# A change to a kernel

A Trainium2 kernel in Tile. Each change is traced through the code before it is run; then its result is given, and at the end why.

## The inputs

From the reference program:

~~~python
D_MODEL = 1024
BATCH = 1
SEQ = 512
DEPTH = 2
EPS = 1e-6
ROPE_THETA = 10000.0
D_FF = 2816
CONV_K = 4
BLOCK = 128
D_MIX = 2 * D_MODEL
SSD_WIDTH = D_MIX // 2
SSD_HEAD_DIM = 64
SSD_HEADS = SSD_WIDTH // SSD_HEAD_DIM
SSD_GROUPS = 2
SSD_STATE = 128
SSD_CONV_DIM = SSD_WIDTH + 2 * SSD_GROUPS * SSD_STATE
SSD_CHUNK = 128
ML_WIDTH = D_MIX - SSD_WIDTH
ML_HEADS = 4
ML_V_DIM = ML_WIDTH // ML_HEADS
ML_QK_DIM = ML_V_DIM // 2
ML_CHUNK = 128
HY_SPLITS = (SSD_WIDTH, SSD_CONV_DIM, SSD_HEADS, ML_HEADS * ML_QK_DIM, ML_HEADS * ML_QK_DIM,
             ML_WIDTH, ML_WIDTH, ML_HEADS, ML_HEADS)
HY_IN = sum(HY_SPLITS)
ATT_HEAD_DIM = 64
ATT_HEADS = D_MODEL // ATT_HEAD_DIM
IDX_HEADS = ATT_HEADS // 2
IDX_DIM = ATT_HEAD_DIM
TOPK_MAX = 256
SA_SPLITS = (ATT_HEADS * ATT_HEAD_DIM, ATT_HEAD_DIM, ATT_HEAD_DIM, IDX_HEADS * IDX_DIM, IDX_DIM, IDX_HEADS)
SA_IN = sum(SA_SPLITS)
N_EVEN = (DEPTH + 1) // 2
N_ODD = DEPTH // 2
~~~

The reference program's inputs, by name, type and shape:

~~~text
x: float32 [1, 512, 1024]
positions: int32 [1, 512]
ffn_norm: float32 [2, 2, 1024]
ffn_w_gate: float32 [2, 2, 1024, 2816]
ffn_w_up: float32 [2, 2, 1024, 2816]
ffn_w_down: float32 [2, 2, 2816, 1024]
mix_norm: float32 [2, 1024]
hy_w_in: float32 [1, 1024, 5656]
hy_conv_w: float32 [1, 4, 1536]
hy_conv_b: float32 [1, 1536]
hy_dt_bias: float32 [1, 16]
hy_a_log: float32 [1, 16]
hy_d_skip: float32 [1, 16]
hy_ssd_norm: float32 [1, 1024]
hy_igate_bias: float32 [1, 4]
hy_fgate_bias: float32 [1, 4]
hy_mlstm_norm: float32 [1, 1024]
hy_w_out: float32 [1, 2048, 1024]
sa_w_in: float32 [1, 1024, 1736]
sa_q_norm: float32 [1, 64]
sa_k_norm: float32 [1, 64]
sa_w_out: float32 [1, 1024, 1024]
~~~

## The kernel

This version passes the check below. Parts that the changes do not touch are left out, as marked.

~~~python
import math
from contextlib import ExitStack
from itertools import chain
import concourse.bass as bass
import concourse.tile as tile
from concourse import mybir
from concourse.masks import make_identity
F32 = mybir.dt.float32
F32R = mybir.dt.float32r
AF = mybir.ActivationFunctionType
ALU = mybir.AluOpType
AX = mybir.AxisListType
P = 128
T = 512
NB = T // P
D = 1024
KC = D // P
FF = 2816
EPS = 1e-6
ROPE_THETA = 10000.0
TOPK = 128
IDX_SCALE = 8 ** -0.5 * 64 ** -0.5
NOTCAUSAL, TAKEN = -3.0e38, -3.4e38
PI32 = 3.1415927410125732
ROUND = 1.5 * 2.0 ** 23
def _pieces(x, n, bits=11):
    out = []
    for _ in range(n):
        m, e = math.frexp(x)
        p = math.ldexp(round(math.ldexp(m, bits)), e - bits)
        out.append(p)
        x -= p
    return out
PERIODS = [(p, _pieces(p, 4)) for p in (2 * math.pi * 512, 2 * math.pi)]
NBIG, BIG = 15, 2056
def bigpad(s):
    n = 1
    for x in s[1:]:
        n *= x
    return (BIG // n, *s[1:])
def weave(main, filler, ratio):
    due = 0.0
    for _ in main:
        due += ratio
        while due >= 1.0:
            next(filler, None)
            due -= 1.0
    drain(filler)
def drain(steps):
    for _ in steps:
        pass
class Feat:
    def __init__(self, tiles):
        self.tiles = tiles
    def __getitem__(self, k):
        return self.tiles[k // 4][:, k % 4]
class Trunk:
    def __init__(self, tc, a, out):
        self.tc, self.nc, self.a, self.out = tc, tc.nc, a, out
    def slot(self, name, dt=F32, shape=(4, T)):
        return self.big.tile([P, *shape], dt, name=name, tag="big", padded_shape=[P, *bigpad(shape)])
    def feat(self, name, n, dt=F32):
        return Feat([self.slot(f"{name}{i}", dt) for i in range(n // 4)])
    def aux(self, name, shape):
        return self.ps_aux.tile([P, *shape], F32, name=name, tag="aux")
    def mmps(self, name, shape=(T,)):
        return self.ps_mm.tile([P, *shape], F32, name=name, tag="mm")
    def split(self, hi, lo, src, eng="act"):
        nc = self.nc
        if eng == "act":
            nc.scalar.activation(hi, src, AF.Copy)
        else:
            nc.vector.tensor_copy(hi, src)
        nc.vector.tensor_tensor(lo, src, hi.bitcast(F32), op=ALU.subtract)
    def whalf(self, raw, n, w):
        hi = self.whl.tile([P, n, w], F32R, name="whi", tag="whi", padded_shape=[P, 1024 // w, w] if 1024 % w == 0 else [P, n, 256])
        lo = self.whl.tile([P, n, w], F32R, name="wlo", tag="wlo", padded_shape=[P, 1024 // w, w] if 1024 % w == 0 else [P, n, 256])
        self.split(hi, lo, raw)
        return hi, lo
    def wraw_tile(self):
        return self.wraw.tile([P, KC, 256], F32, name="wraw", tag="wraw")
    def wload(self, src, lazy=False):
        n = src.shape[0] // P
        raw = self.wraw_tile()[:, 0:n, 0 : src.shape[1]]
        self.nc.sync.dma_start(raw, src.rearrange("(k p) n -> p k n", p=P))
        half = lambda h: self.whalf(raw[:, :, h * P : (h + 1) * P], n, P)
        return half if lazy else [half(h) for h in range(2)]
    def wcols(self, w, c0):
        return self.wload(w[:, c0 : c0 + 256])
    def mm3(self, out, l, r, start, stop):
        mm = self.nc.tensor.matmul
        mm(out, l[0], r[0], start=start, stop=False)
        mm(out, l[0], r[1], start=False, stop=False)
        mm(out, l[1], r[0], start=False, stop=stop)
    def gemm_feat(self, ps, w):
        for k in range(KC):
            self.mm3(ps, (w[0][:, k], w[1][:, k]), (self.xg[0][k], self.xg[1][k]), k == 0, k == KC - 1)
    def setup(self):
        nc, a = self.nc, self.a
        c = self.const
        self.ident = c.tile([P, P], F32, name="ident")
        make_identity(nc, self.ident)
        self.mhalf = c.tile([P, NB], F32, name="mhalf")
        nc.vector.memset(self.mhalf, -0.5)
        self.ones = c.tile([P, P], F32, name="ones")
        nc.vector.memset(self.ones, 1.0)
        self.ones1 = self.ones[:, 0:1]
        self.par = c.tile([P, P], F32, name="par")
        self.params(0, 48, ((0, 32, "ffn_norm", "l i (c p) -> (l i c) p"), (32, 48, "mix_norm", "l (c p) -> (l c) p")))
    def params(self, lo, hi, parts):
        nc = self.nc
        rows = self.tmp.tile([P, P], F32, name="prow", tag="t1")
        for r0, r1, name, form in parts:
            nc.scalar.dma_start(rows[r0 - lo : r1 - lo], self.a[name].rearrange(form, p=P))
        pt = self.aux("ptpar", (P,))
        nc.tensor.transpose(pt[:, 0 : hi - lo], rows[0 : hi - lo], self.ident[0 : hi - lo, 0 : hi - lo])
        nc.vector.tensor_copy(self.par[:, lo:hi], pt[:, 0 : hi - lo])
    def setup_hybrid(self):
        nc, a = self.nc, self.a
# ... lines 120 to 124 left out
        self.triu = c.tile([P, P], F32, name="triu")
        nc.gpsimd.affine_select(
            out=self.triu, in_=self.ones, pattern=[[1, P]], base=0, channel_multiplier=-1, compare_op=ALU.is_ge, fill=0.0
        )
        self.last = c.tile([P, P], F32, name="last")
        nc.gpsimd.affine_select(
            out=self.last, in_=self.ones, pattern=[[0, P]], base=-(P - 1), channel_multiplier=1, compare_op=ALU.is_ge,
            fill=0.0,
        )
    def gain(self, which, k):
        return self.par[:, which * KC + k : which * KC + k + 1]
    def convp(self, k, c):
        return self.par[:, 48 + k * 12 + c : 49 + k * 12 + c]
    def load_x(self, which, ahead=()):
        nc = self.nc
        xin = [self.slot(f"xin{i}", F32, (2, NB, 256)) for i in range(2)]
        first = []
        for i in range(4):
# ... lines 143 to 145 left out
            )
            if i < len(ahead):
                first.append(self.wload(ahead[i], lazy=True))
        for k in range(KC):
            pt = self.mmps("pxt")
            for b in range(NB):
                nc.tensor.transpose(
                    pt[:, b * P : (b + 1) * P],
                    xin[k // 4][:, (k // 2) % 2, b, (k % 2) * P : (k % 2 + 1) * P],
                    self.ident,
                )
            nc.vector.tensor_copy(self.xT[:, k], pt)
            if k % 2 and which is not None:
                self.prep(which, k - 1)
            if k == 1:
                first = [W(0) for W in first]
        return first
    def split_gain(self, hi, lo, src, g):
        nc = self.nc
        nc.scalar.activation(hi, src, AF.Copy, scale=g)
        nc.vector.scalar_tensor_tensor(lo, src, g, hi.bitcast(F32), op0=ALU.mult, op1=ALU.subtract)
    def prep(self, which, k):
# ... lines 168 to 170 left out
        for j in (k, k + 1):
            self.split_gain(self.xgn[0][j], self.xgn[1][j], self.xT[:, j], self.gain(which, j))
            if j == 0:
                self.ssq = self.tmp.tile([P, T], F32, name="ssq", tag="ssq", bufs=1)
                nc.scalar.activation(self.ssq, self.xT[:, j], AF.Square)
            else:
                sq = self.tmp.tile([P, T], F32, name="sq", tag="t1")
                nc.scalar.activation(sq, self.xT[:, j], AF.Square)
                nc.gpsimd.tensor_tensor(self.ssq, self.ssq, sq, op=ALU.add)
        if k == KC - 2:
            self.xg, self.pending = self.xgn, 2
    def rms_col(self, ssq, n):
        nc = self.nc
        ps = self.aux("pssq", (T,))
        for b in range(NB):
            nc.tensor.matmul(ps[:, b : b + 1], ssq[:, b * P : (b + 1) * P], self.ones1, start=True, stop=True)
        ms = self.small.tile([P, NB], F32, name="ms")
        nc.vector.tensor_scalar(ms, ps[:, 0:NB], 1.0 / n, EPS, op0=ALU.mult, op1=ALU.add)
        rcol = self.small.tile([P, NB], F32, name="rcol")
        nc.gpsimd.tensor_tensor(rcol, ms, self.mhalf, op=ALU.pow)
        return rcol
    def rows_of(self, cols, name="prow"):
        n = cols.shape[-1]
        pr = self.aux(name, (n, P))
        for b in range(n):
            self.nc.tensor.transpose(pr[:, b], cols[:, b : b + 1].to_broadcast([P, P]), self.ident)
        return pr
    def settle(self):
        nc = self.nc
        if self.pending == 2:
            self.rcol = self.rms_col(self.ssq, D)
        if self.pending == 1:
            self.rrow = self.small.tile([P, T], F32, name="rrow", tag="rrow", bufs=1)
            nc.scalar.activation(self.rrow, self.rows_of(self.rcol).rearrange("p a b -> p (a b)"), AF.Copy)
        self.pending = max(self.pending - 1, 0)
    def ffn(self, l, i, nxt, first=()):
# ... lines 207 to 210 left out
        for cp in range(nch // 2):
            c0 = cp * 256 + (P if first and not cp else 0)
            col = slice(c0, cp * 256 + 256)
            G = self.wload(wg[:, col], lazy=True)
            U = self.wload(wu[:, col], lazy=True)
            h = self.slot("hid", F32R)
            for m in range(2):
                pg, pu = self.mmps("pg"), self.mmps("pu")
                early = first and not cp
                self.gemm_feat(pg, first[0] if early and not m else G(0 if early else m))
                self.settle()
                self.gemm_feat(pu, first[1] if early and not m else U(0 if early else m))
                self.settle()
                t1 = self.tmp.tile([P, T], F32, name="t1", tag="t1")
                nc.vector.tensor_tensor(t1, pg, self.rrow, op=ALU.mult)
                nc.scalar.activation(t1, t1, AF.Silu)
                t2 = self.tmp.tile([P, T], F32, name="t2", tag="t2")
# ... lines 228 to 231 left out
        self.project(wd, hid, 0.5, nxt, ((0, 8), (8, 16), (16, 22)))
    def project(self, w, hid, scale, nxt, cuts, group=1):
        nc = self.nc
        first, last = cuts[0][0], cuts[-1][1] - 1
        for d0 in range(0, 4, group):
            dps = range(d0, d0 + group)
            po = {(dp, m): self.mmps("po") for dp in dps for m in range(2)}
            for c0, c1 in cuts:
                for dp in dps:
                    wt = self.wload(w[c0 * P : c1 * P, dp * 256 : (dp + 1) * 256], lazy=True)
                    for m in range(2):
                        hi, lo = wt(m)
                        for c in range(c0, c1):
                            self.mm3(po[dp, m], (hi[:, c - c0], lo[:, c - c0]), hid[c], c == first, c == last)
            for dp in dps:
                for m in range(2):
                    k = 2 * dp + m
                    if scale == 1.0:
                        nc.vector.tensor_tensor(self.xT[:, k], po[dp, m], self.xT[:, k], op=ALU.add)
                    else:
                        nc.vector.scalar_tensor_tensor(
                            self.xT[:, k], po[dp, m], scale, self.xT[:, k], op0=ALU.mult, op1=ALU.add
                        )
                if nxt is None:
                    self.store(dp)
                else:
                    self.prep(nxt, 2 * dp)
    def store(self, dp):
        nc = self.nc
        for b in range(0, NB, 2):
# ... lines 262 to 269 left out
            ot = self.tmp.tile([P, 2, 256], F32, name="ot", tag="t1")
# ... lines 271 to 274 left out
    def hybrid(self, nxt):
# ... lines 276 to 289 left out
        def projections():
            for t, c0, sc in ((q, Q0, 128 ** -0.5), (k, K0, 1.0)):
                for cp in range(2):
                    W = self.wload(w[:, c0 + cp * 256 : c0 + cp * 256 + 256], lazy=True)
# ... lines 294 to 329 left out
    def conv(self, w, X0, cp, xs, bc):
        nc = self.nc
        W = self.wload(w[:, X0 + cp * 256 : X0 + cp * 256 + 256], lazy=True)
        for m in range(2):
# ... lines 334 to 337 left out
            u = self.tmp.tile([P, 4 + T], F32, name="u", tag="e1")
            nc.gpsimd.memset(u[:, 0:4], 0.0)
            nc.vector.tensor_tensor(u[:, 4:], ps, self.rrow, op=ALU.mult)
            acc = self.tmp.tile([P, T], F32, name="acc", tag="e2")
# ... lines 342 to 351 left out
    def gate(self, w, Z0, xs, hid):
        nc = self.nc
        for grp in range(2):
            for cp in range(2):
                c0 = Z0 + grp * 512 + cp * 256
                W = self.wload(w[:, c0 : c0 + 256], lazy=True)
                for m in range(2):
# ... lines 359 to 361 left out
                    t1 = self.tmp.tile([P, T], F32, name="t1", tag="t1")
# ... lines 363 to 365 left out
                    if c % 4 == 0:
                        ssq = self.tmp.tile([P, T], F32, name="ssq", tag="ssq", bufs=1)
                        nc.scalar.activation(ssq, xs[c], AF.Square)
                    else:
                        sq = self.tmp.tile([P, T], F32, name="sq", tag="t2")
# ... lines 371 to 375 left out
            r = self.tmp.tile([P, T], F32, name="rgrp", tag="ssq", bufs=1)
# ... lines 377 to 383 left out
    def gemm_tok(self, w, c0, n, evac):
        pad = 512 if n > 256 else 256
        kr, kh = 2048 // pad, 1024 // pad
        ps = [self.mmps("ptok", (pad,)) for _ in range(NB)]
        for k0 in range(0, KC, kr):
            raw = self.wraw.tile([P, kr, n], F32, name="wraw", tag="wraw", padded_shape=[P, kr, pad])
            self.nc.sync.dma_start(
                raw, w[k0 * P : (k0 + kr) * P, c0 : c0 + n].rearrange("(k p) n -> p k n", p=P)
            )
            for k1 in range(0, kr, kh):
                W = self.whalf(raw[:, k1 : k1 + kh], kh, n)
                for b in range(NB):
                    tok = slice(b * P, (b + 1) * P)
                    for j in range(kh):
                        k = k0 + k1 + j
                        self.mm3(
                            ps[b][:, 0:n],
                            (self.xg[0][k][:, tok], self.xg[1][k][:, tok]),
                            (W[0][:, j], W[1][:, j]),
                            k == 0,
                            k == KC - 1,
                        )
                    if k == KC - 1:
                        evac(b, ps[b][:, 0:n])
                self.settle()
                yield
    def gates(self, w, cols, g):
# ... lines 411 to 422 left out
        gbias = self.gsm.tile([P, 24], F32, name="gbias", tag="gbias")
        nc.vector.tensor_copy(gbias, vec[:, 0, 0:24])
        nega = self.gsm.tile([P, 16], F32, name="nega", tag="nega")
        nc.scalar.activation(nega, vec[:, 0, 24:40], AF.Exp)
        nc.vector.tensor_scalar(nega, nega, -1.0, None, op0=ALU.mult)
        self.dskip = self.gsm.tile([P, KC], F32, name="dskip", tag="dskip")
        nc.vector.tensor_copy(self.dskip, vec[:, 1, 0:KC])
        W = self.whalf(raw, KC, P)
        ps = self.mmps("pgate")
# ... lines 432 to 434 left out
        t = self.tmp.tile([P, T], F32, name="gt", tag="t1")
        nc.vector.tensor_tensor(t, ps, self.rrow, op=ALU.mult)
# ... lines 437 to 439 left out
        st = lambda name, n: self.gsm.tile([P, NB, n], F32, name=name, tag=name)
        tt, ts, stt = nc.vector.tensor_tensor, nc.vector.tensor_scalar, nc.vector.scalar_tensor_tensor
# ... lines 442 to 447 left out
        nc.scalar.activation(u, u, AF.Exp, scale=-1.0)
        ts(s, u, 2.0, None, op0=ALU.add)
# ... lines 450 to 457 left out
        stt(p, y, 0.0, p, op0=ALU.max, op1=ALU.add)
# ... lines 459 to 480 left out
        pr = self.aux("pur", (P,))
        nc.tensor.transpose(pr[0:16], uu.rearrange("p a b -> p (a b)"), self.ident)
        ur = self.gsm.tile([16, 2, P], F32, name="gur", tag="gur")
# ... lines 484 to 505 left out
        nc.scalar.activation(em, em, AF.Exp, scale=-1.0)
        g.update(u=uu, ms=ms, mt=mt, aa=aa, wk=wk, em=em)
    def ssd(self, xs, bc, g):
# ... lines 509 to 520 left out
        def block(c):
# ... lines 522 to 533 left out
            cbs[c] = self.tmp.tile([P, 2, P], F32, name="cb", tag="cb")
            nc.scalar.activation(cbs[c], pcb, AF.Copy)
        def decays(c, q):
            tok, hs, n = slice(c * P, (c + 1) * P), slice(4 * q, 4 * q + 4), q // 2
            rows = self.rows_of(g["acs"][:, c, hs], "pacs")
            e = self.tmp.tile([P, 4, P], F32, name="e", tag="e1")
# ... lines 540 to 548 left out
            ce = self.tmp.tile([P, 4, P], F32, name="ce", tag="e2")
            nc.scalar.activation(ce, rows, AF.Exp)
            tt(ce, ce, bc[:, 2 + n, tok].unsqueeze(1).to_broadcast([P, 4, P]), op=ALU.mult)
            return e, ce
        def outputs(c, q, e, ce):
            tok = slice(c * P, (c + 1) * P)
            xdc = xd[c // 2][:, c % 2]
            py = self.aux("py", (2, P))
            for j in range(4):
                hd = 4 * q + j
                o = py[(hd % 2) * 64 : (hd % 2 + 1) * 64, j // 2]
                nc.tensor.matmul(o, xdc[:, hd], e[:, j], start=True, stop=(c == 0))
                if c:
                    nc.tensor.matmul(o, st[:, hd], ce[:, j], start=False, stop=True)
            for j in range(2):
                f = 2 * q + j
                nc.vector.scalar_tensor_tensor(
                    xs[f][:, tok], xs[f][:, tok], self.dskip[:, f : f + 1], py[:, j], op0=ALU.mult, op1=ALU.add
                )
        def state(c):
            xdc = xd[c // 2][:, c % 2]
            xe = self.tmp.tile([P, 16, 64], F32, name="xe", tag="xe", bufs=1)
            tt(xe, xdc, g["de"][:, c].unsqueeze(2).to_broadcast([P, 16, 64]), op=ALU.mult)
            new = st if c else self.tmp.tile([P, 16, 64], F32, name="hst", tag="hst", bufs=1)
            if c:
                tt(new, st, g["dc"][:, c].unsqueeze(2).to_broadcast([P, 16, 64]), op=ALU.mult)
            for n in range(2):
                psl = self.aux("psl", (8, 64))
                nc.tensor.matmul(psl, btok[:, c, n], xe[:, 8 * n : 8 * n + 8], start=True, stop=True)
                o = new[:, 8 * n : 8 * n + 8]
                if c:
                    tt(o, o, psl, op=ALU.add)
                else:
                    nc.vector.tensor_copy(o, psl)
            return new
        steps = [(c, q) for c in range(NB) for q in range(4)]
        block(0)
        ahead = decays(0, 0)
        for i, (c, q) in enumerate(steps):
            now = ahead
            if i + 1 < len(steps):
                if q == 3:
                    block(c + 1)
                ahead = decays(*steps[i + 1])
            yield
            outputs(c, q, *now)
            if q == 3 and c < NB - 1:
                st = state(c)
    def mlstm(self, q, k, v, og, g):
        nc = self.nc
        tt = nc.vector.tensor_tensor
        ktok = self.slot("ktok", F32, (NB, 4, P))
        st = None
        def weights(c):
            tok = slice(c * P, (c + 1) * P)
            if c < NB - 1:
                pk = self.aux("pkt", (4, P))
                for h in range(4):
                    nc.tensor.transpose(pk[:, h], k[:, h, tok], self.ident)
                tt(ktok[:, c], pk, g["wk"][:, c].unsqueeze(2).to_broadcast([P, 4, P]), op=ALU.mult)
            rows = self.rows_of(g["mt"][:, c], "pmt")
            e = self.tmp.tile([P, 4, P], F32, name="e", tag="e1")
            tt(e, g["u"][:, c].unsqueeze(2).to_broadcast([P, 4, P]), rows, op=ALU.subtract)
            nc.gpsimd.affine_select(
                out=e, in_=e, pattern=[[0, 4], [1, P]], base=0, channel_multiplier=-1, compare_op=ALU.is_ge,
                fill=-1.0e30,
            )
            nc.scalar.activation(e, e, AF.Exp)
            pS = self.aux("pS", (4, P))
            for h in range(4):
                nc.tensor.matmul(pS[:, h], k[:, h, tok], q[:, h, tok], start=True, stop=True)
            tt(e, e, pS, op=ALU.mult)
            if c == 0:
                return e, None
            qs = self.tmp.tile([P, 4, P], F32, name="qs", tag="e2")
            tt(qs, g["ms"][:, c].unsqueeze(2).to_broadcast([P, 4, P]), rows, op=ALU.subtract)
            nc.scalar.activation(qs, qs, AF.Exp)
            tt(qs, qs, q[:, :, tok], op=ALU.mult)
            return e, qs
        ahead = weights(0)
        for c in range(NB):
            e, qs = ahead
            if c < NB - 1:
                ahead = weights(c + 1)
            yield
            vc, oc = v[c // 2][:, c % 2], og[c // 2][:, c % 2]
            ev = self.gsm.tile([P, 4, 4], F32, name="gev", tag="gev", bufs=2)
            den, ss, rd, r = (ev[:, i] for i in range(4))
            for h in range(4):
                pn = self.aux("pn", (257,))
                nc.tensor.matmul(pn, e[:, h], vc[:, h], start=True, stop=(c == 0))
                if c:
                    nc.tensor.matmul(pn, qs[:, h], st[:, h], start=False, stop=True)
                nc.scalar.activation(den[:, h : h + 1], pn[:, 256:257], AF.Copy)
                sq = self.tmp.tile([P, 256], F32, name="hsq", tag="t2")
                nc.scalar.activation(sq, pn[:, 0:256], AF.Square, accum_out=ss[:, h : h + 1])
                tt(oc[:, h], oc[:, h], pn[:, 0:256], op=ALU.mult)
                if h == 1:
                    yield
            if c < NB - 1:
                new = st if c else self.tmp.tile([P, 4, 257], F32, name="cst", tag="hst", bufs=1)
                for h in range(4):
                    pc = self.aux("pc", (257,))
                    nc.tensor.matmul(pc, ktok[:, c, h], vc[:, h], start=True, stop=True)
                    if c:
                        nc.vector.scalar_tensor_tensor(
                            new[:, h], st[:, h], g["aa"][:, c, h : h + 1], pc, op0=ALU.mult, op1=ALU.add
                        )
                    else:
                        nc.vector.tensor_copy(new[:, h], pc)
                st = new
# ... lines 660 to 663 left out
            tt(r, r, rd, op=ALU.mult)
            nc.vector.tensor_scalar(r, r, 1.0 / 256, EPS, op0=ALU.mult, op1=ALU.add)
            nc.gpsimd.tensor_tensor(r, r, self.mhalf, op=ALU.pow)
            tt(r, r, rd, op=ALU.mult)
            tt(oc, oc, r.unsqueeze(2).to_broadcast([P, 4, 256]), op=ALU.mult)
    def rope_tables(self):
        nc, a = self.nc, self.a
        tab = self.slot("tab", F32, (6, NB, 64))
        s = self.slot("angs", F32, (8, NB, 32))
        pi = self.gsm.tile([P, NB], mybir.dt.int32, name="posi", tag="posi")
        nc.scalar.dma_start(pi, a["positions"].rearrange("e (b p) -> p (e b)", p=P))
        pos = self.gsm.tile([P, NB], F32, name="pos", tag="pos")
        nc.vector.tensor_copy(pos, pi)
        inv = self.gsm.tile([P, 32], F32, name="inv", tag="inv")
        for i in range(32):
            nc.gpsimd.memset(inv[:, i : i + 1], ROPE_THETA ** (-2.0 * i / 64))
        g = self.gsm.tile([P, 2, 64], F32, name="qkg", tag="qkg")
        nc.scalar.dma_start(g[:, 0], a["sa_q_norm"].partition_broadcast(P))
        nc.scalar.dma_start(g[:, 1], a["sa_k_norm"].partition_broadcast(P))
        tt, ts, stt = nc.vector.tensor_tensor, nc.vector.tensor_scalar, nc.vector.scalar_tensor_tensor
        ang, k = s[:, 0], s[:, 1]
        tt(ang, pos.unsqueeze(2).to_broadcast([P, NB, 32]), inv.unsqueeze(1).to_broadcast([P, NB, 32]), op=ALU.mult)
        for period, parts in PERIODS:
            ts(k, ang, 1.0 / period, ROUND, op0=ALU.mult, op1=ALU.add)
            ts(k, k, ROUND, None, op0=ALU.subtract)
            for c in parts:
                stt(ang, k, -c, ang, op0=ALU.mult, op1=ALU.add)
        ts(ang, ang, PI32, -PI32, op0=ALU.min, op1=ALU.max)
        ab = s[:, 2]
        stt(ab, ang, -1.0, ang, op0=ALU.mult, op1=ALU.max)
        ts(ab, ab, -1.0, PI32 / 2, op0=ALU.mult, op1=ALU.add)
        for h in range(2):
            half = slice(h * 32, h * 32 + 32)
            nc.scalar.activation(tab[:, 0, :, half], ab, AF.Sin)
            nc.scalar.activation(tab[:, 1, :, half], ang, AF.Sin)
        for i in range(2):
            for j in range(2):
                tt(tab[:, 2 + 2 * i + j], tab[:, j], g[:, i].unsqueeze(1).to_broadcast([P, NB, 64]), op=ALU.mult)
        return tab
    def rope(self, x, n, cos, sin, pool=False):
        nc = self.nc
        tt = nc.vector.tensor_tensor
        p1 = self.tmp.tile([P, n, 64], F32, name="p1", tag="xe", bufs=1)
        p2 = self.tmp.tile([P, n, 64], F32, name="p2", tag="hst", bufs=1)
        (nc.gpsimd if pool else nc.vector).tensor_tensor(p2, x, sin.unsqueeze(1).to_broadcast([P, n, 64]), op=ALU.mult)
        tt(p1, x, cos.unsqueeze(1).to_broadcast([P, n, 64]), op=ALU.mult)
        tt(x[:, :, 0:32], p1[:, :, 0:32], p2[:, :, 32:64], op=ALU.subtract)
        tt(x[:, :, 32:64], p2[:, :, 0:32], p1[:, :, 32:64], op=ALU.add)
    def attention(self, nxt):
        nc, a = self.nc, self.a
        tt, ts, stt = nc.vector.tensor_tensor, nc.vector.tensor_scalar, nc.vector.scalar_tensor_tensor
        w = a["sa_w_in"][0]
        K0, NI = 1024, 712
        V, QI, KI, WI = 64, 128, 640, 704
        tab = self.rope_tables()
        causal = self.tmp.tile([P, P], F32, name="causal", tag="cb")
        nc.gpsimd.memset(causal, 0.0)
        nc.gpsimd.affine_select(
            out=causal, in_=causal, pattern=[[-1, P]], base=0, channel_multiplier=1, compare_op=ALU.is_ge, fill=-1.0e30
        )
        mh16 = self.gsm.tile([P, 16], F32, name="mh16", tag="mh16")
        nc.gpsimd.memset(mh16, -0.5)
        pr = [self.slot("pr", F32, (2, NI)) for _ in range(2)]
        def put(b, c0, n, ps):
            nc.scalar.activation(pr[b // 2][:, b % 2, c0 : c0 + n], ps, AF.Copy, scale=self.rcol[:, b : b + 1])
        for c0, n in ((0, 512), (512, 200)):
            drain(self.gemm_tok(w, K0 + c0, n, lambda b, ps, c0=c0, n=n: put(b, c0, n, ps)))
        q = [self.slot("q", F32, (2, D)) for _ in range(2)]
        def queries():
            for h in range(2):
                yield from self.gemm_tok(w, h * 512, 512, lambda b, ps, h=h: nc.scalar.activation(
                    q[b // 2][:, b % 2, h * 512 : (h + 1) * 512], ps, AF.Copy, scale=self.rcol[:, b : b + 1]))
        kT = self.slot("kT", F32, (2, T))
        kk = self.slot("kk", F32, (NB, 2, P))
        qiT = self.slot("qiT", F32, (NB, 4, P))
        score = self.slot("score", F32, (3, T))
        mask = [causal] + [score[:, j - 1, 0 : (j + 1) * P] for j in range(1, NB)]
        kss = self.gsm.tile([P, NB], F32, name="kss", tag="kss")
        def indexer():
            for b in range(NB):
                t = pr[b // 2][:, b % 2]
                self.rope(t[:, QI : QI + 576].rearrange("p (n d) -> p n d", d=64), 9, tab[:, 0, b], tab[:, 1, b], True)
                sq = self.tmp.tile([P, 64], F32, name="ksq", tag="t1")
                nc.scalar.activation(sq, t[:, 0:64], AF.Square, accum_out=kss[:, b : b + 1])
                kn = kss[:, b : b + 1]
                ts(kn, kn, 1.0 / 64, EPS, op0=ALU.mult, op1=ALU.add)
                nc.gpsimd.tensor_tensor(kn, kn, mh16[:, 0:1], op=ALU.pow)
                ts(t[:, 0:64], t[:, 0:64], kn, None, op0=ALU.mult)
                self.rope(t[:, 0:64].rearrange("p (n d) -> p n d", d=64), 1, tab[:, 4, b], tab[:, 5, b])
                for i, c0 in ((0, 0), (1, KI)):
                    nc.gpsimd.tensor_copy(
                        kk[:, b, i].rearrange("p (r d) -> p r d", r=2),
                        t[:, c0 : c0 + 64].unsqueeze(1).to_broadcast([P, 2, 64]),
                    )
                ts(t[:, WI : WI + 8], t[:, WI : WI + 8], IDX_SCALE, None, op0=ALU.mult)
                pq = self.aux("pqi", (4, P))
                for i in range(4):
                    nc.tensor.transpose(pq[:, i], t[:, QI + i * P : QI + (i + 1) * P], self.ident)
                nc.scalar.activation(qiT[:, b], pq, AF.Copy)
                pk = self.aux("pkk", (2, P))
                for i in range(2):
                    nc.tensor.transpose(pk[:, i], kk[:, b, i], self.ident)
                nc.scalar.activation(kT[:, :, b * P : (b + 1) * P], pk, AF.Copy)
                yield
                if b == 0:
                    continue
                n, sc = (b + 1) * P, mask[b]
                for h in range(8):
                    hp = slice((h % 2) * 64, (h % 2 + 1) * 64)
                    ps = self.aux("psc", (T,))
                    nc.tensor.matmul(ps[:, 0:n], qiT[hp, b, h // 2], kT[hp, 1, 0:n], start=True, stop=True)
                    rl = self.tmp.tile([P, T], F32, name="rl", tag="e2")
                    nc.scalar.activation(rl[:, 0:n], ps[:, 0:n], AF.Relu)
                    wh = t[:, WI + h : WI + h + 1]
                    if h == 0:
                        ts(sc, rl[:, 0:n], wh, None, op0=ALU.mult)
                    else:
                        stt(sc, rl[:, 0:n], wh, sc, op0=ALU.mult, op1=ALU.add)
                    if h == 3:
                        yield
                nc.gpsimd.affine_select(
                    out=sc[:, b * P : n], in_=sc[:, b * P : n], pattern=[[-1, P]], base=0, channel_multiplier=1,
                    compare_op=ALU.is_ge, fill=NOTCAUSAL,
                )
                yield
        weave(indexer(), queries(), 0.8)
        best = [self.topk(mask[j], j) if j else iter(()) for j in range(NB)]
        drain(best[1])
        qT = [self.slot("qT", F32, (2, 8, P)) for _ in range(2)]
        qn = self.gsm.tile([P, NB, 16], F32, name="qn", tag="qn")
        o = [self.feat("oh", KC, F32R), self.feat("ol", KC, F32R)]
        def prepare(b):
            x = q[b // 2][:, b % 2]
            x3 = x.rearrange("p (n d) -> p n d", d=64)
            sq = self.tmp.tile([P, 16, 64], F32, name="qsq", tag="xe", bufs=1)
            nc.scalar.activation(sq, x3, AF.Square)
            nc.vector.tensor_reduce(qn[:, b], sq, axis=AX.X, op=ALU.add)
            ts(qn[:, b], qn[:, b], 64 * EPS, None, op0=ALU.add)
            nc.gpsimd.tensor_tensor(qn[:, b], qn[:, b], mh16, op=ALU.pow)
            self.rope(x3, 16, tab[:, 2, b], tab[:, 3, b], True)
            for h in range(2):
                pq = self.aux("pqt", (4, P))
                for i in range(4):
                    nc.tensor.transpose(pq[:, i], x[:, (4 * h + i) * P : (4 * h + i + 1) * P], self.ident)
                nc.scalar.activation(qT[b // 2][:, b % 2, 4 * h : 4 * h + 4], pq, AF.Copy)
        def weights(b, g8, par):
            n = (b + 1) * P
            hp = slice(par * 64, par * 64 + 64)
            p = self.slot("p", F32, (4, T))
            st = self.gsm.tile([P, 4, 4], F32, name="st", tag="gst", bufs=4)
            mx, nm, sm, rs = (st[:, i] for i in range(4))
            r = qn[:, b].rearrange("p (a two) -> p two a", two=2)[:, par, 4 * g8 : 4 * g8 + 4]
            for i in range(4):
                ps = self.mmps("pqk")
                nc.tensor.matmul(
                    ps[:, 0:n], qT[b // 2][hp, b % 2, 4 * g8 + i], kT[hp, 0, 0:n], start=True, stop=True
                )
                nc.vector.tensor_tensor_reduce(
                    p[:, i, 0:n], ps[:, 0:n], mask[b], scale=1.0, scalar=-3.0e38, op0=ALU.add, op1=ALU.max,
                    accum_out=mx[:, i : i + 1],
                )
            stt(nm, mx, -1.0, r, op0=ALU.mult, op1=ALU.mult)
            for i in range(4):
                nc.scalar.activation(
                    p[:, i, 0:n], p[:, i, 0:n], AF.Exp, bias=nm[:, i : i + 1], scale=r[:, i : i + 1],
                    accum_out=sm[:, i : i + 1],
                )
            nc.vector.reciprocal(rs, sm)
            for i in range(4):
                nc.gpsimd.tensor_scalar(p[:, i, 0:n], p[:, i, 0:n], rs[:, i : i + 1], 0.0, op0=ALU.mult, op1=ALU.add)
            return p
        def values(b, g8, p):
            po = self.aux("po", (4, P))
            for s in range(b + 1):
                pT = []
                for par in range(2):
                    pt = self.aux("ppt", (4, P))
                    for i in range(4):
                        nc.tensor.transpose(pt[:, i], p[par][:, i, s * P : (s + 1) * P], self.ident)
                    pT.append(self.tmp.tile([P, 4, P], F32, name="pT", tag=f"e{par + 1}"))
                    if par:
                        nc.vector.tensor_copy(pT[par], pt)
                    else:
                        nc.scalar.activation(pT[par], pt, AF.Copy)
                for par in range(2):
                    nc.tensor.matmul(
                        po[par * 64 : par * 64 + 64], pr[s // 2][:, s % 2, V : V + 64], pT[par],
                        start=(s == 0), stop=(s == b),
                    )
            tok = slice(b * P, (b + 1) * P)
            oh, ol = (x.tiles[g8][:, :, tok] for x in o)
            nc.scalar.activation(oh, po, AF.Copy)
            tt(ol, po, oh.bitcast(F32), op=ALU.subtract)
        def heads():
            steps = [(b, g8) for b in range(NB) for g8 in range(2)]
            prepare(0)
            prepare(1)
            ahead = [weights(*steps[0], par) for par in range(2)]
            for i, (b, g8) in enumerate(steps):
                p, ahead = ahead, []
                for par in range(2):
                    if i + 1 < len(steps):
                        drain(best[steps[i + 1][0]])
                        ahead.append(weights(*steps[i + 1], par))
                    if par and g8 == 0 and b + 2 < NB:
                        prepare(b + 2)
                    yield
                values(b, g8, p)
        weave(heads(), chain(*best), 3.5)
        self.project(a["sa_w_out"][0], [(o[0][k], o[1][k]) for k in range(KC)], 1.0, nxt, ((0, 4), (4, 8)), 2)
    def topk(self, sc, j):
        nc = self.nc
        for r in range(TOPK // 8):
            m8 = self.gsm.tile([P, 8], F32, name="m8", tag=f"m8{j}", bufs=2)
            nc.vector.max(m8, sc)
            nc.vector.match_replace(sc, m8, sc, TAKEN)
            if r == TOPK // 8 - 1:
                nc.vector.tensor_scalar(sc, sc, 0.5 * (NOTCAUSAL + TAKEN), -1.0e30, op0=ALU.is_gt, op1=ALU.mult)
            yield
    STAGES = ("ffn00", "mix0", "ffn01", "ffn10", "mix1", "ffn11")
    NORM = dict(ffn00=0, ffn01=1, ffn10=2, ffn11=3, mix0=4, mix1=5)
    def run(self, stages=STAGES):
        tc = self.tc
        with ExitStack() as ctx:
            pool = lambda n, b, **k: ctx.enter_context(tc.tile_pool(name=n, bufs=b, **k))
            PS = dict(space=bass.MemoryType.PSUM)
# ... lines 890 to 894 left out
            self.whl = pool("whlp", 2)
            self.tmp = pool("tmp", 2)
            self.big = pool("bigp", NBIG)
            self.ps_mm = pool("ps_mm", 4, **PS)
            self.ps_aux = pool("ps_aux", 4, **PS)
            self.xT = self.res.tile([P, KC, T], F32, name="xT")
            self.setup()
            norms = [self.NORM[s] for s in stages] + [None]
            first = []
            if stages[0].startswith("ffn"):
                l, i = int(stages[0][3]), int(stages[0][4])
                first = self.load_x(norms[0], [self.a[n][l, i][:, 0:P] for n in ("ffn_w_gate", "ffn_w_up")])
            else:
                self.load_x(norms[0])
            self.setup_hybrid()
            for s, nxt in zip(stages, norms[1:]):
# ... lines 911 to 913 left out
                elif s == "mix0":
                    self.hybrid(nxt)
                else:
                    self.attention(nxt)
def trunk_kernel(tc, a, out):
    Trunk(tc, a, out).run()
_INS = [
# ... lines 921 to 924 left out
def kernel(**inputs):
    import numpy as np
    import concourse.bacc as bacc
    from concourse.bass_utils import run_bass_kernel_spmd
    nc = bacc.Bacc("TRN2", target_bir_lowering=False, num_devices=1)
    arrays, aps = {}, {}
    for name in _INS:
        v = np.ascontiguousarray(inputs[name])
        arrays[f"in_{name}"] = v
        aps[name] = nc.dram_tensor(f"in_{name}", v.shape, mybir.dt.from_np(v.dtype), kind="ExternalInput").ap()
    out = nc.dram_tensor("out_y", (1, T, D), F32, kind="ExternalOutput").ap()
# ... lines 936 to 940 left out
~~~

## The check

Each version is built for the chip and then run in the instruction-level simulator with its race detector on. The run must end, and the outputs must be finite and agree with the reference within bounds. A version can fail by a data race, a semaphore race, a deadlock, NaN or inf, wrong values, a read of memory that it has not written, or a refusal by the build. The simulator fills memory that was never written with NaN and refuses most reads of bytes that still belong to an earlier tile. Tile gives a tile its slot at its first write; tiles of one tag take their slots in the order in which the code first writes them, while other ready work may be reordered; a deadlock over slots is found when the kernel is built.

## Change 1, to the kernel above

~~~diff
--- before.py
+++ after.py
@@ -32,14 +32,15 @@
         x -= p
     return out
 PERIODS = [(p, _pieces(p, 4)) for p in (2 * math.pi * 512, 2 * math.pi)]
+WEAVE = ((0.4, 0.6), (3.5,))
 NBIG, BIG = 15, 2056
 def bigpad(s):
     n = 1
     for x in s[1:]:
         n *= x
     return (BIG // n, *s[1:])
-def weave(main, filler, ratio):
-    due = 0.0
+def weave(main, filler, ratio, lead=0.0):
+    due = lead
     for _ in main:
         due += ratio
         while due >= 1.0:
@@ -729,83 +730,93 @@
         for c0, n in ((0, 512), (512, 200)):
             drain(self.gemm_tok(w, K0 + c0, n, lambda b, ps, c0=c0, n=n: put(b, c0, n, ps)))
         q = [self.slot("q", F32, (2, D)) for _ in range(2)]
-        def queries():
-            for h in range(2):
-                yield from self.gemm_tok(w, h * 512, 512, lambda b, ps, h=h: nc.scalar.activation(
-                    q[b // 2][:, b % 2, h * 512 : (h + 1) * 512], ps, AF.Copy, scale=self.rcol[:, b : b + 1]))
+        def queries(h):
+            yield from self.gemm_tok(w, h * 512, 512, lambda b, ps: nc.scalar.activation(
+                q[b // 2][:, b % 2, h * 512 : (h + 1) * 512], ps, AF.Copy, scale=self.rcol[:, b : b + 1]))
         kT = self.slot("kT", F32, (2, T))
         kk = self.slot("kk", F32, (NB, 2, P))
         qiT = self.slot("qiT", F32, (NB, 4, P))
         score = self.slot("score", F32, (3, T))
         mask = [causal] + [score[:, j - 1, 0 : (j + 1) * P] for j in range(1, NB)]
         kss = self.gsm.tile([P, NB], F32, name="kss", tag="kss")
+        def rotate(b):
+            t = pr[b // 2][:, b % 2]
+            sq = self.tmp.tile([P, 64], F32, name="ksq", tag="t1")
+            nc.scalar.activation(sq, t[:, 0:64], AF.Square, accum_out=kss[:, b : b + 1])
+            kn = kss[:, b : b + 1]
+            ts(kn, kn, 1.0 / 64, EPS, op0=ALU.mult, op1=ALU.add)
+            nc.gpsimd.tensor_tensor(kn, kn, mh16[:, 0:1], op=ALU.pow)
+            self.rope(t[:, QI : QI + 576].rearrange("p (n d) -> p n d", d=64), 9, tab[:, 0, b], tab[:, 1, b], True)
+            ts(t[:, 0:64], t[:, 0:64], kn, None, op0=ALU.mult)
+            self.rope(t[:, 0:64].rearrange("p (n d) -> p n d", d=64), 1, tab[:, 4, b], tab[:, 5, b])
+            for i, c0 in ((0, 0), (1, KI)):
+                nc.gpsimd.tensor_copy(
+                    kk[:, b, i].rearrange("p (r d) -> p r d", r=2),
+                    t[:, c0 : c0 + 64].unsqueeze(1).to_broadcast([P, 2, 64]),
+                )
+            ts(t[:, WI : WI + 8], t[:, WI : WI + 8], IDX_SCALE, None, op0=ALU.mult)
+        def turn(b):
+            t = pr[b // 2][:, b % 2]
+            pq = self.aux("pqi", (4, P))
+            for i in range(4):
+                nc.tensor.transpose(pq[:, i], t[:, QI + i * P : QI + (i + 1) * P], self.ident)
+            nc.scalar.activation(qiT[:, b], pq, AF.Copy)
+            pk = self.aux("pkk", (2, P))
+            for i in range(2):
+                nc.tensor.transpose(pk[:, i], kk[:, b, i], self.ident)
+            nc.scalar.activation(kT[:, :, b * P : (b + 1) * P], pk, AF.Copy)
+        def scores(b):
+            t = pr[b // 2][:, b % 2]
+            n, sc = (b + 1) * P, mask[b]
+            for h in range(8):
+                hp = slice((h % 2) * 64, (h % 2 + 1) * 64)
+                ps = self.aux("psc", (T,))
+                nc.tensor.matmul(ps[:, 0:n], qiT[hp, b, h // 2], kT[hp, 1, 0:n], start=True, stop=True)
+                rl = self.tmp.tile([P, T], F32, name="rl", tag="e2")
+                nc.scalar.activation(rl[:, 0:n], ps[:, 0:n], AF.Relu)
+                wh = t[:, WI + h : WI + h + 1]
+                if h == 0:
+                    ts(sc, rl[:, 0:n], wh, None, op0=ALU.mult)
+                else:
+                    stt(sc, rl[:, 0:n], wh, sc, op0=ALU.mult, op1=ALU.add)
+                if h == 3:
+                    yield
+            nc.gpsimd.affine_select(
+                out=sc[:, b * P : n], in_=sc[:, b * P : n], pattern=[[-1, P]], base=0, channel_multiplier=1,
+                compare_op=ALU.is_ge, fill=NOTCAUSAL,
+            )
+            yield
         def indexer():
+            rotate(0)
+            rotate(1)
             for b in range(NB):
-                t = pr[b // 2][:, b % 2]
-                self.rope(t[:, QI : QI + 576].rearrange("p (n d) -> p n d", d=64), 9, tab[:, 0, b], tab[:, 1, b], True)
-                sq = self.tmp.tile([P, 64], F32, name="ksq", tag="t1")
-                nc.scalar.activation(sq, t[:, 0:64], AF.Square, accum_out=kss[:, b : b + 1])
-                kn = kss[:, b : b + 1]
-                ts(kn, kn, 1.0 / 64, EPS, op0=ALU.mult, op1=ALU.add)
-                nc.gpsimd.tensor_tensor(kn, kn, mh16[:, 0:1], op=ALU.pow)
-                ts(t[:, 0:64], t[:, 0:64], kn, None, op0=ALU.mult)
-                self.rope(t[:, 0:64].rearrange("p (n d) -> p n d", d=64), 1, tab[:, 4, b], tab[:, 5, b])
-                for i, c0 in ((0, 0), (1, KI)):
-                    nc.gpsimd.tensor_copy(
-                        kk[:, b, i].rearrange("p (r d) -> p r d", r=2),
-                        t[:, c0 : c0 + 64].unsqueeze(1).to_broadcast([P, 2, 64]),
-                    )
-                ts(t[:, WI : WI + 8], t[:, WI : WI + 8], IDX_SCALE, None, op0=ALU.mult)
-                pq = self.aux("pqi", (4, P))
-                for i in range(4):
-                    nc.tensor.transpose(pq[:, i], t[:, QI + i * P : QI + (i + 1) * P], self.ident)
-                nc.scalar.activation(qiT[:, b], pq, AF.Copy)
-                pk = self.aux("pkk", (2, P))
-                for i in range(2):
-                    nc.tensor.transpose(pk[:, i], kk[:, b, i], self.ident)
-                nc.scalar.activation(kT[:, :, b * P : (b + 1) * P], pk, AF.Copy)
                 yield
-                if b == 0:
-                    continue
-                n, sc = (b + 1) * P, mask[b]
-                for h in range(8):
-                    hp = slice((h % 2) * 64, (h % 2 + 1) * 64)
-                    ps = self.aux("psc", (T,))
-                    nc.tensor.matmul(ps[:, 0:n], qiT[hp, b, h // 2], kT[hp, 1, 0:n], start=True, stop=True)
-                    rl = self.tmp.tile([P, T], F32, name="rl", tag="e2")
-                    nc.scalar.activation(rl[:, 0:n], ps[:, 0:n], AF.Relu)
-                    wh = t[:, WI + h : WI + h + 1]
-                    if h == 0:
-                        ts(sc, rl[:, 0:n], wh, None, op0=ALU.mult)
-                    else:
-                        stt(sc, rl[:, 0:n], wh, sc, op0=ALU.mult, op1=ALU.add)
-                    if h == 3:
-                        yield
-                nc.gpsimd.affine_select(
-                    out=sc[:, b * P : n], in_=sc[:, b * P : n], pattern=[[-1, P]], base=0, channel_multiplier=1,
-                    compare_op=ALU.is_ge, fill=NOTCAUSAL,
-                )
-                yield
-        weave(indexer(), queries(), 0.8)
+                turn(b)
+                if b + 2 < NB:
+                    rotate(b + 2)
+                if b:
+                    yield from scores(b)
+        weave(indexer(), queries(0), *WEAVE[0])
         best = [self.topk(mask[j], j) if j else iter(()) for j in range(NB)]
-        drain(best[1])
         qT = [self.slot("qT", F32, (2, 8, P)) for _ in range(2)]
         qn = self.gsm.tile([P, NB, 16], F32, name="qn", tag="qn")
         o = [self.feat("oh", KC, F32R), self.feat("ol", KC, F32R)]
-        def prepare(b):
-            x = q[b // 2][:, b % 2]
+        def prepare(b, h):
+            x = q[b // 2][:, b % 2, h * 512 : (h + 1) * 512]
             x3 = x.rearrange("p (n d) -> p n d", d=64)
-            sq = self.tmp.tile([P, 16, 64], F32, name="qsq", tag="xe", bufs=1)
+            r = qn[:, b, 8 * h : 8 * h + 8]
+            sq = self.tmp.tile([P, 8, 64], F32, name="qsq", tag="t2")
             nc.scalar.activation(sq, x3, AF.Square)
-            nc.vector.tensor_reduce(qn[:, b], sq, axis=AX.X, op=ALU.add)
-            ts(qn[:, b], qn[:, b], 64 * EPS, None, op0=ALU.add)
-            nc.gpsimd.tensor_tensor(qn[:, b], qn[:, b], mh16, op=ALU.pow)
-            self.rope(x3, 16, tab[:, 2, b], tab[:, 3, b], True)
-            for h in range(2):
-                pq = self.aux("pqt", (4, P))
-                for i in range(4):
-                    nc.tensor.transpose(pq[:, i], x[:, (4 * h + i) * P : (4 * h + i + 1) * P], self.ident)
-                nc.scalar.activation(qT[b // 2][:, b % 2, 4 * h : 4 * h + 4], pq, AF.Copy)
+            nc.vector.tensor_reduce(r, sq, axis=AX.X, op=ALU.add)
+            ts(r, r, 64 * EPS, None, op0=ALU.add)
+            nc.gpsimd.tensor_tensor(r, r, mh16[:, 0:8], op=ALU.pow)
+            self.rope(x3, 8, tab[:, 2, b], tab[:, 3, b], True)
+        def turn_queries(b, h):
+            pq = self.aux("pqt", (4, P))
+            for i in range(4):
+                c0 = h * 512 + i * P
+                nc.tensor.transpose(pq[:, i], q[b // 2][:, b % 2, c0 : c0 + P], self.ident)
+            nc.scalar.activation(qT[b // 2][:, b % 2, 4 * h : 4 * h + 4], pq, AF.Copy)
         def weights(b, g8, par):
             n = (b + 1) * P
             hp = slice(par * 64, par * 64 + 64)
@@ -854,22 +865,34 @@
             oh, ol = (x.tiles[g8][:, :, tok] for x in o)
             nc.scalar.activation(oh, po, AF.Copy)
             tt(ol, po, oh.bitcast(F32), op=ALU.subtract)
+        steps = [(0, 0), (1, 0), (0, 1), (1, 1), (2, 0), (2, 1), (3, 0), (3, 1)]
         def heads():
-            steps = [(b, g8) for b in range(NB) for g8 in range(2)]
-            prepare(0)
-            prepare(1)
-            ahead = [weights(*steps[0], par) for par in range(2)]
-            for i, (b, g8) in enumerate(steps):
+            second = queries(1)
+            prepare(0, 0)
+            next(second)
+            prepare(1, 0)
+            turn_queries(0, 0)
+            ahead = [weights(0, 0, par) for par in range(2)]
+            drain(best[1])
+            for i, (b, h) in enumerate(steps):
                 p, ahead = ahead, []
+                if i == 0:
+                    next(second)
+                elif i == 1:
+                    drain(second)
+                    prepare(0, 1)
+                    prepare(1, 1)
+                elif i + 2 < len(steps):
+                    prepare(*steps[i + 2])
+                if i + 1 < len(steps):
+                    drain(best[steps[i + 1][0]])
+                    turn_queries(*steps[i + 1])
                 for par in range(2):
                     if i + 1 < len(steps):
-                        drain(best[steps[i + 1][0]])
                         ahead.append(weights(*steps[i + 1], par))
-                    if par and g8 == 0 and b + 2 < NB:
-                        prepare(b + 2)
                     yield
-                values(b, g8, p)
-        weave(heads(), chain(*best), 3.5)
+                values(b, h, p)
+        weave(heads(), chain(*best), *WEAVE[1])
         self.project(a["sa_w_out"][0], [(o[0][k], o[1][k]) for k in range(KC)], 1.0, nxt, ((0, 4), (4, 8)), 2)
     def topk(self, sc, j):
         nc = self.nc
~~~

### Trace

1. Hunks in order.
 - `WEAVE` is new and `weave` gains `lead=0.0`.
 - `queries` takes `h`, so only half 0 is woven with the indexer.
 - The indexer is cut into `rotate`, `turn` and `scores`. It touches `pr`, `kk`, `kT`, `qiT`, `score`, `kss`, and tags `t1`, `xe`, `hst`, `e2`, `aux`.
 - `prepare(b, h)` handles 512 columns and `qsq` moves from `xe` to `t2`. The transposes move to `turn_queries(b, h)`.
 - `heads` runs `queries(1)` itself, over a new step order. This touches tag `mm` (4 banks) and tag `big` (15 slots).

2. Does the indexer still write before it reads? Code order is rotate 0, rotate 1, yield, turn 0, rotate 2; then yield, turn 1, rotate 3, scores 1; then turn 2, scores 2; turn 3, scores 3. `turn(b)` reads `t[:, 128:640]` and `kk[:, b]`, both finished by `rotate(b)`. `scores(3)` reads `kT[hp, 1, 0:512]`, written by turns 0 to 3, and `t[:, 704:712]`, scaled in `rotate(3)`. Each mask that `scores` builds is first written whole by `ts(sc, ...)` at h == 0. The norm factor `kn` is computed from columns 0:64 before they are scaled. The early rope touches 128:704, so moving it below the square changes nothing. The data closes.

3. The first weave. The indexer yields 4 + 3·2 = 10 times. `gemm_tok` with n = 512 has pad 512, kr 4, kh 2, so it yields four times. With lead 0.6 and ratio 0.4 the filler first steps at about yield 1, then near 4, 6 and 9. Rounding can only shift a step, because `drain(filler)` finishes it. All of q's columns 0:512 exist before `heads`. The lambda's `h` is the generator's own parameter, so it does not go stale.

4. `prepare(b, h)`. The view is [P, 8, 64], and `r = qn[:, b, 8h:8h+8]` matches the reduction's 8 outputs and `mh16[:, 0:8]`. `qsq` is 2048 bytes per partition, the size of the largest other `t2` tiles. Rope with n = 8 fits under the existing [16, 64] size of `xe` and under `hst`. `weights` reads a = 4·g8..4·g8+3, two heads each, that is heads 8·g8..8·g8+7: exactly the half prepared. The GpSimd operands are all SBUF. This closes.

5. Is every half ready in the new order? Before the loop: prepare (0,0), (1,0) and turn (0,0). i = 0 turns (1,0). i = 1 drains `second`, prepares (0,1), (1,1) and turns (0,1). i = 2 prepares (2,0) and turns (1,1). i = 3 prepares (2,1) and turns (2,0). i = 4 prepares (3,0) and turns (2,1). i = 5 prepares (3,1) and turns (3,0). i = 6 turns (3,1), and i = 7 only runs values. Each turn follows its prepare, and no half-1 prepare precedes the drain. Masks: `best[1]` is drained before weights (1,0), `best[2]` at i = 3 before weights (2,0), `best[3]` at i = 5 before weights (3,0). Output columns are addressed by `tok` and `g8`, so order does not matter there. The data order closes.

6. Can tag `mm` deadlock? `next(second)` makes the first matmul write into all four `ptok` banks. `weights(0, 0, par)` then asks for `pqk`, a fifth `mm` tile, while the evacuation of `ptok` is traced only at i = 1 by `drain(second)`. If code order bound everything this would hang; first writes within a tag are bound, while other ready work may move. The remaining GEMM steps need `wraw`, `whi`, `wlo`, `self.xg` and `rcol`; none uses `pqk` or anything derived from it. The evacuation writes columns 512:1024 of q, while the pending turns of half 0 read 0:512 and the ropes write inside 0:512. The turns write `qT[0]` at `b % 2` = 0 and 1, disjoint from each other. So `ptok` completes, frees its banks, and `pqk` follows. No cycle.

7. Is that freedom really relied on in the passing code? Count its `big` slots at old i = 2: tab 1, pr 2, q[1] 1, kT 1, score 1, qT 2, o 4, p(1,0) 2, which is 14. Weights (1,1) add two: 16 against 15. The release can come from `prepare(3)` or `values(1, 0)`, both traced later, or from `qT[0]`, which ends with the matmuls of weights (1,1) itself. Slot waits passed by later traced work are therefore not shown to be needed there.

8. Count `big` now. `self.xg` (four tiles, by `feat` of 8 twice; its allocation in `prep` is left out) stays live longer. After the indexer: xg 4, tab 1, pr 2, q 2, kT 1, score 1 = 11; kk, qiT and angs are finished. qT[0] gives 12, p(0,0) 14, first p(1,0) 15, second p(1,0) 16. It waits for xg, freed by `second`, or for p(0,0), freed once its transposes in `values(0, 0)` finish. Neither needs a later `big` tile: `po` can be complete before `oh` gets a slot. After xg goes: 12 live, plus oh0 and ol0 = 14. p(0,0) leaves, p(0,1) enters: 14. p(1,0) leaves, p(1,1) enters: 14.

9. Continue. `values(0, 1)` writes oh1 (15) and ol1 after the transposes that release p(0,1), so it settles at 14; q[0] ends after turn (1,1): 13. qT[1] makes 14, p(2,0) 16 at worst, but qT[0] ends with weights (1,1), giving 15, and p(1,1) is released by transposes needing only `aux`, `e1`, `e2`. At i = 4: tab, pr 2, q[1], kT, score, qT[1], o 4, p(2,0) 2, p(2,1) 2 = 15. At i = 5, p(2,0) leaves before p(3,0) enters. No cycle.

10. `aux`, four banks: `values` holds `po` plus two `ppt`; `pqt` is evacuated at once to a qT slot that step 9 finds available. `po(0,0)` waits on oh0, behind p(1,0), behind xg; the GEMM takes no `aux`. Closed. `xe` and `hst` with one buffer each are written and consumed inside each rope.

11. PSUM accumulation: each `ptok` is a whole bank of 512 fp32, so `start=True` in `pqk` or `aux` tiles cannot clear its written bits. The Trainium skill (PSUM) says a first matmul clears its own 2 KiB bank only over the quadrants it writes. The partial sums survive the longer interleaving. `values` puts its two parities on partitions 0:64 and 64:128, different quadrants, as needed for its two open groups.

12. Weighing. No unwritten read, wrong index or illegal operand appears. The riskiest access is `pqk` requested while four `ptok` banks are open. It closes through `drain(second)`, whose work has no dependence on `weights`, and through free reordering. The remaining doubt is how the builder handles that slot wait and the tightened `big` budget. The forecast is that the version passes.

Verdict before the run: it passes the check (chance of passing: 80 in 100).

### Result

The version passed the check.

## Why change 1 passed

A near version read memory that it had not written, or went out of bounds:

~~~text
RuntimeError: Attempt to read data for sbuf tensor q_10326 (id: 1101) accessed memory that's potentially conflicting with
  - hid_8746 (line 62, 
~~~

From that version to this one:

~~~diff
--- before.py
+++ after.py
@@ -876,11 +876,12 @@
             drain(best[1])
             for i, (b, h) in enumerate(steps):
-                if i < 2:
+                p, ahead = ahead, []
+                if i == 0:
                     next(second)
-                if i == 2:
+                elif i == 1:
                     drain(second)
                     prepare(0, 1)
-                p, ahead = ahead, []
-                if i + 2 < len(steps) and steps[i + 2] != (0, 1):
+                    prepare(1, 1)
+                elif i + 2 < len(steps):
                     prepare(*steps[i + 2])
                 if i + 1 < len(steps):
~~~

The easiest break is a read of columns 512:1024 of `q` before `queries(1)` has filled them. `gemm_tok` yields four times for 512 columns, and only its fourth trip reaches `if k == KC - 1`, where `evac` writes `q`. One `next(second)` before the loop and one at i = 0 cover two trips. At i = 1 `drain(second)` runs the other two before `prepare(0, 1)`, `prepare(1, 1)` and `turn_queries(0, 1)`.

The near version drained at i = 2. With the same `steps`, i = 1 made only the third `next(second)`, so nothing had been evacuated. Its guard `steps[i + 2] != (0, 1)` held back only (0, 1). As `steps[3]` is (1, 1), `prepare(1, 1)` ran at i = 1, and `turn_queries(0, 1)` followed in the same trip. Both read the unwritten half. The message fits: a read of `q_10326` met bytes that still belonged to `hid_8746`. The first offender is likely the `AF.Square` in `prepare(1, 1)`, since the message names no instruction.

The deciding rule is the checker's refusal to read bytes of an earlier tile. The dependence on program order comes from the code: a write traced later cannot supply an earlier read.

On a chip. No chip run of this version is shown, and a pass in the simulator leaves that open.

The trace in hindsight. Step 5 decided it: it walks every trip and finds that "no half-1 prepare precedes the drain", which is exactly what the near version broke. Recounted, the four GEMM yields, ten indexer yields, filler steps near 1, 4, 6 and 9, the 11 to 16 `big` slots and the 15 at i = 4 all hold. The pass settles the doubts of step 12: the `pqk` tiles requested behind four open `ptok` banks, and the tight `big` budget, build and run in the simulator. Step 8 rested partly on `prep`, whose allocation is left out, and steps 6 and 7 on an inference about how the builder reorders work. Step 12 ranked the bank wait as riskiest, while the near run shows the drain's place mattered as well.

To carry over. When a producer generator is split across loop trips, count its yields up to the one that writes the result, and check that every prepare and transpose of that half, including those issued one or two steps ahead, is traced after that trip.
